# A change to a kernel

A Trainium2 kernel in raw Bass. Each change is traced through the code before it is run; then its result is given, and at the end why.

## The inputs

From the reference program:

~~~python
D_MODEL = 1024
BATCH = 1
SEQ = 512
DEPTH = 1
DEC_BATCH = 8
DEC_SEQ = 1
PAST_LEN = 4096
PAGE_SIZE = 128
MIX_WIDTH = D_MODEL
LRU_WIDTH = MIX_WIDTH // 2
LRU_HEADS = 8
LRU_HEAD_DIM = LRU_WIDTH // LRU_HEADS
CONV_WIDTH = 4
LRU_C = 8.0
MLA_WIDTH = MIX_WIDTH - LRU_WIDTH
MLA_HEADS = 8
QK_NOPE_DIM = 64
QK_ROPE_DIM = 32
QK_HEAD_DIM = QK_NOPE_DIM + QK_ROPE_DIM
V_HEAD_DIM = MLA_WIDTH // MLA_HEADS
Q_LORA_RANK = 256
KV_LORA_RANK = 128
ROPE_THETA = 10000.0
ATTN_SCALE = QK_HEAD_DIM ** -0.5
D_FF = 2816
FFN_CONV_WIDTH = 3
Q_BLOCK = 128
EPS = 1e-6
IN_COLS = 2 * LRU_WIDTH + Q_LORA_RANK + KV_LORA_RANK + QK_ROPE_DIM
IN_SPLITS = (LRU_WIDTH, 2 * LRU_WIDTH, 2 * LRU_WIDTH + Q_LORA_RANK,
             2 * LRU_WIDTH + Q_LORA_RANK + KV_LORA_RANK)
kernel_name = 'hymba_rglru_mla_convffn_adaln_step'
~~~

The reference program's inputs, by name, type and shape:

~~~text
x_prompt: float32 [1, 512, 1024]
x_sample: float32 [8, 1, 1024]
cache_kv_latent: float32 [1, 320, 128, 128]
cache_k_rope: float32 [1, 320, 128, 32]
state_lru_h: float32 [1, 8, 512]
state_lru_conv: float32 [1, 8, 3, 512]
state_ffn_conv: float32 [1, 8, 2, 5632]
page_table: int32 [8, 32]
c_prompt: float32 [1, 1024]
c_sample: float32 [8, 1024]
w_ada: float32 [1, 1024, 6144]
b_ada: float32 [1, 6144]
norm1_g: float32 [1, 1024]
w_in: float32 [1, 1024, 1440]
lru_conv_w: float32 [1, 4, 512]
lru_conv_b: float32 [1, 512]
lru_w_a: float32 [1, 8, 64, 64]
lru_b_a: float32 [1, 512]
lru_w_x: float32 [1, 8, 64, 64]
lru_b_x: float32 [1, 512]
lru_lambda: float32 [1, 512]
q_lora_norm_g: float32 [1, 256]
w_uq: float32 [1, 256, 768]
q_nope_norm_g: float32 [1, 64]
q_rope_norm_g: float32 [1, 32]
kv_lora_norm_g: float32 [1, 128]
k_rope_norm_g: float32 [1, 32]
w_ukv: float32 [1, 128, 1024]
k_nope_norm_g: float32 [1, 64]
lru_out_norm_g: float32 [1, 512]
mla_out_norm_g: float32 [1, 512]
w_o: float32 [1, 1024, 1024]
norm2_g: float32 [1, 1024]
w_up: float32 [1, 1024, 5632]
ffn_conv_w: float32 [1, 3, 5632]
ffn_conv_b: float32 [1, 5632]
w_down: float32 [1, 2816, 1024]
~~~

## The kernel

This version passes the check below. Parts that the changes do not touch are left out, as marked.

~~~python
import math
from contextlib import ExitStack
import concourse.bass as bass
from concourse import mybir
F32 = mybir.dt.float32
FR = mybir.dt.float32r
I32 = mybir.dt.int32
ALU = mybir.AluOpType
ACT = mybir.ActivationFunctionType
AX = mybir.AxisListType
RMAX = bass.bass_isa.ReduceOp.max
P = 128
D = 1024
KT = D // P
NP, NS = 512, 8
T = NP + NS
H = T // 2
LT = 4
# ... lines 19 to 98 left out
class Steps:
    def __init__(self, eng, sem):
        self.eng, self.sem, self.n, self.base = eng, sem, 0, 0
    def did(self, ins):
        ins.then_inc(self.sem, 1)
        self.n += 1
        return self.base + self.n
    def need(self, v):
        self.eng.wait_ge(self.sem, v)
    def seq(self, ins):
        self.need(self.did(ins))
    def enter(self, i, per):
        self.start, self.base, self.n, self.per = self.n, self.n + i * per, 0, per
    def leave(self, laps):
        assert self.n == self.per, (self.n, self.per)
# ... lines 114 to 123 stand in the diff
               "q2", "q3", "w11", "kv0", "kv1"])
# ... lines 125 to 131 stand in the diff
        jobs[name] = slot + 4 * used[slot]
        used[slot] += 1
    for name, slot in PREP_ORDER:
        jobs[name] = slot + 4 * used[slot]
        used[slot] += 1
    return jobs, used
J_IN, USED = number_jobs()
# ... lines 139 to 142 left out
J_ROW += [J_IN[f"r{n}"] for n in range(2, 6)]
J_COL += [J_IN[f"c{n}"] for n in range(2, 6)]
# ... lines 145 to 194 left out
def build(nc, t):
    with ExitStack() as ctx:
        def sb(name, shape, dt=F32):
            return ctx.enter_context(nc.sbuf_tensor(name, shape, dt))
# ... lines 199 to 201 left out
        def sem(name):
            return ctx.enter_context(nc.semaphore(name))
# ... lines 204 to 207 left out
        xT = sb("xT", [P, KT, T])
# ... lines 209 to 211 left out
        sq = sb("sq", [P, KT, T])
        rs = sb("rs", [P, T])
        modT = sb("modT", [P, 48, 9])
        gmod = sb("gmod", [P, KT, 9])
# ... lines 216 to 224 left out
        RW = sb("RW", [P, 12288])
        rb_at = -(-nc.sbuf_base // 32) * 32
        RB = sb("RB", [P, RB_SIZE])
        ring = RW[:, 0:8192].rearrange("p (c k n) -> p c k n", c=4, k=2)
        RA = RW[:, 8256:11328].rearrange("p (c k n) -> p c k n", c=3, k=KT)
        def C(name, w=P, rows=(0, P)):
            return cst[rows[0]:rows[1], CC[name]:CC[name] + w]
        ident, ones = C("ident"), C("ones")
# ... lines 233 to 246 left out
        XC, TI, AA, TA, GG = [RB[:, n:n + LT * T].rearrange("p (t n) -> p t n", t=LT) for n in (2092, 4172, 6252, 9040, 11120)]
# ... lines 248 to 329 left out
        hH, hL = parts_at("normed", [P, KT, T], h_at)
        actH, actL = parts_at("hidden", [P, FT, T], rb_at)
        h2 = RB[:, 2 * FF:2 * FF + KT * T].rearrange("p (k n) -> p k n", k=KT)
        h1 = RB[:, 6252:6252 + 2 * LT * T].rearrange("p (k n) -> p k n", k=KT)
        h1L = nc.alloc_sbuf_tensor_at("input_low", [P, KT, T], FR, offset=rw_at + 4 * 4096)
        wiH, wiL = parts_at("input_weights", [P, 2, KT, P], behind_at)
# ... lines 336 to 346 left out
        y_tok = [RB[:, D * n:D * n + D] for n in range(5)]
        ft_tok = sq[0:10, :, :].rearrange("p k n -> p (k n)")[:, 1536:1536 + 2 * D]
        assert 2 * FT * P <= KT * T + 1536
        def ft_width(n):
            return min(D, 2 * FF - D * n)
        ps = [ctx.enter_context(nc.psum_tensor(f"ps{i}", [P, 2, 512], F32)) for i in range(4)]
        psum_full = [sem(f"psum_full{i}") for i in range(4)]
        psum_free = [sem(f"psum_free{i}") for i in range(4)]
        def halves(j, rows=(0, P)):
            return ps[j % 4][rows[0]:rows[1], :, 0:H]
        def flat(j):
            return ps[j % 4][:, :, :].rearrange("p a b -> p (a b)")
        def two(ap):
            return ap.rearrange("p (a n) -> p a n", a=2)
        s_ident = sem("identity_in")
        s_cst = sem("other_consts_in")
        s_par = sem("params_in")
        s_x = [sem(f"x_in{h}") for h in range(2)]
        s_c = sem("conditions_in")
        s_nsum = sem("squares_added")
# ... lines 367 to 372 stand in the diff
        s_win = [sem(f"w_in_in{i}") for i in range(3)]
        s_bd = sem("gate_weights_in")
        s_bdz = sem("gate_weights_cleared")
        s_out = sem("outputs_stored")
        s_kept = sem("last_rows_stored")
        s_silu = sem("silu_c_done")
        s_sq = sem("squares_done")
        s_rs = sem("rstd_done")
        s_h = sem("normed_done")
# ... lines 382 to 447 left out
        s_wfhi = sem("first_output_weights_high")
        s_wflo = sem("first_output_weights_low")
        s_rhi = sem("recurrent_high")
        s_rlo = sem("recurrent_low")
        s_olr = sem("samples_latent_mix_in_psum")
        s_ol = sem("samples_latent_mix_done")
        s_wihi = sem("input_weights_high")
# ... lines 455 to 461 stand in the diff
        s_fst = sem("ffn_state_in")
        s_cv = sem("conv_done")
        s_ge = sem("gelu_gate_done")
        s_hid = sem("hidden_done")
        s_x2 = sem("x2_done")
        s_xcd = sem("x_conv_used")
        s_wq = sem("query_and_value_weights_in")
# ... lines 469 to 481 left out
        def full(eng, j, lap=0):
            eng.wait_ge(psum_full[j % 4], j // 4 + 1 + lap)
        def claim(eng, j, lap=0):
            if j // 4 >= 1 or not isinstance(lap, int):
                eng.wait_ge(psum_free[j % 4], j // 4 + lap)
        def free_value(j, lap=0):
            return j // 4 + 1 + lap
        def kslot(j):
            return ps[j % 3]
# ... lines 491 to 496 left out
        def bank(name):
            return ps[3][:, BANK[name], :]
# ... lines 499 to 506 left out
        def chunk_used(eng, c):
            if c % 4 == 3:
                full(eng, J_ROW[c // 4])
# ... lines 510 to 514 left out
        @block.sync
        def _(sp):
            x3 = t["x_prompt"].rearrange("b (a p) d -> p (b a) d", p=P)
            sp.dma_start(cst[:, 0:2 * P], t["consts"][:, 0:2 * P]).then_inc(s_ident, 16)
            sp.dma_start(c_tok[0:1, :], t["c_prompt"]).then_inc(s_c, 16)
            sp.dma_start(c_tok[1:9, :], t["c_sample"]).then_inc(s_c, 16)
            sp.dma_start(xs_tok, t["x_sample"].rearrange("b s d -> (b s) d")).then_inc(s_c, 16)
# ... lines 522 to 528 stand in the diff
            wi = t["w_in"].rearrange("l (k p) n -> p (l k) n", p=P)
            def w_in(n):
                m = WIN_ORDER[n]
                at, w = (0, P) if m < 11 else (NOPE, ROPE)
                if n >= 3:
                    sp.wait_ge(s_wilo, n - 2)
                sp.dma_start(RA[:, n % 3, :, at:at + w], wi[:, :, P * m:P * m + w]).then_inc(s_win[n % 3], 16)
            def x_half(h):
                sp.dma_start(x_tok[:, :, D // 2 * h:D // 2 * h + D // 2], x3[:, :, D // 2 * h:D // 2 * h + D // 2]).then_inc(s_x[h], 16)
            for c in range(8):
                if c >= 4:
                    chunk_used(sp, c - 4)
                modulation(c, c % 4, s_ada[c % 4])
# ... lines 542 to 556 stand in the diff
                for e in range(2):
                    sp.dma_start(BD[64 * e:64 * e + 64, g, :, 64 * e:64 * e + 64], w[e]).then_inc(s_bd, 16)
            def query_weights():
                sp.wait_ge(s_xcd, 1)
                sp.dma_start(WQ, t["w_uq"].rearrange("l (k p) n -> p (l k) n", p=P)).then_inc(s_wq, 16)
                sp.dma_start(wv, t["w_ukv"][0].rearrange("p (h n) -> p h n", h=HEADS)[:, :, NOPE:]).then_inc(s_wq, 16)
            for n, chunks in ((3, ()), (4, (2, 3)), (5, (4,)), (6, (5,)), (7, (6, 7)), (8, (8,)), (9, (9,)), (10, (10, 11)),
                              (11, (12,))):
                w_in(n)
                for c in chunks:
                    later_modulation(c)
                if n == 9:
                    query_weights()
            for c in range(13, 16):
                later_modulation(c)
# ... lines 572 to 574 left out
            for a in range(5):
                sp.wait_ge(psum_free[(J_LOUT[a]) % 4], free_value(J_LOUT[a]))
# ... lines 577 to 580 left out
            for a in range(5, 7):
                sp.wait_ge(psum_free[(J_LOUT[a]) % 4], free_value(J_LOUT[a]))
# ... lines 583 to 586 left out
            full(sp, J_COL[5])
# ... lines 588 to 612 left out
            def last_rows(r):
                for j in J_FT[2 * r:2 * r + 2]:
                    sp.wait_ge(psum_free[j % 4], free_value(j))
# ... lines 616 to 628 left out
            for n in range(5):
                sp.wait_ge(psum_free[(J_Y[n]) % 4], free_value(J_Y[n]))
# ... lines 631 to 637 left out
        def _(pool):
            nc.gpsimd.memset(BD[:, :, :, :], 0.0).then_inc(s_bdz, 1)
            def add_squares(first, n, squares, added):
                for k in range(1, n):
# ... lines 642 to 644 left out
                    nc.gpsimd.tensor_tensor(sq[:, first, :], sq[:, first, :], sq[:, first + k, :], ALU.add).then_inc(s_nsum, 1)
            def in_low(n):
                pool.wait_ge(s_wihi, n + 1)
                nc.gpsimd.tensor_tensor(wiL[:, n % 2, :, :], RA[:, n % 3, :, :], wiH[:, n % 2, :, :].bitcast(F32), ALU.subtract).then_inc(s_wilo, 1)
            pool.wait_ge(s_wilo, 2)
# ... lines 650 to 655 left out
            def fetch(dst, src, rows, done):
                nc.gpsimd.indirect_dma_start(dst.rearrange("p c d -> p (c d)"), None, src, bass.IndirectOffsetOnAxis(ap=rows, axis=0)).then_inc(done, 16)
# ... lines 658 to 723 left out
            with pool.Fori(0, FT // 2) as i:
                for e in range(2):
                    for g in range(2):
                        pool.wait_ge(psum_free[(up_job(2 * e + g)) % 4], free_value(up_job(2 * e + g), i))
                        nc.gpsimd.tensor_copy(UT[:, bass.ds(FT * g + 2 * i + e, 1), :], UU[e][:, g, NP:UW]).then_inc(s_ut, 1)
        @block.tensor
        def _(pe):
# ... lines 731 to 733 left out
            def both(j, lhsT, src, start, stop, rows=(0, P), lap=0):
                for h in range(2):
                    last = mm(ps[j % 4][rows[0]:rows[1], h, 0:H], lhsT, src[:, h * H:(h + 1) * H], start=start, stop=stop)
                return last
            def keep_busy(scratch, n):
                for _ in range(n):
                    mm(scratch, ones, cst[:, 0:2 * P], start=True, stop=True)
            spare = ps[3][:, 1, 0:2 * P]
# ... lines 742 to 745 left out
            last.then_inc(psum_full[J_C % 4], 1)
            def turn_x(k):
# ... lines 748 to 753 left out
                tr(flat(j)[:, NP:T], xs_tok[:, P * k:P * k + P], NS).then_inc(psum_full[j % 4], 1)
            def mod_chunk(n, q, arrived):
# ... lines 756 to 759 left out
                for kk in range(2):
                    k = 2 * q + kk
                    for g in range(4):
                        last = mm(flat(j)[32 * g:32 * g + 32, 0:256], cT[:, k, :], ring[:, q if n < 2 else q % 2, kk, 256 * g:256 * g + 256],
                                  start=(k == 0), stop=(k == KT - 1))
                last.then_inc(s_ada_used if q < 3 else psum_full[j % 4], 1)
            def later_chunk(c):
                mod_chunk(2 + c // 4, c % 4, (s_ada2[c % 2], 16 * (c // 2 + 1)))
            def mod_columns(n):
                j = J_COL[n]
                claim(pe, j)
                pe.wait_ge(psum_free[J_ROW[n] % 4], free_value(J_ROW[n]))
                for m in range(2):
                    last = tr(flat(j)[:, P * m:P * m + P], rows_of(n)[:, P * m:P * m + P], P)
                last.then_inc(psum_full[j % 4], 1)
            def norm_sum(j, n, base, first=0):
                claim(pe, j)
                for k in range(n):
                    pe.wait_ge(s_sq, base + k + 1)
                    last = both(j, ones, sq[:, first + k, :], k == 0, k == n - 1)
                last.then_inc(psum_full[j % 4], 1)
            def added_sum(j, tile, nth):
                claim(pe, j)
                pe.wait_ge(s_nsum, nth)
                both(j, ones, sq[:, tile, :], True, True).then_inc(psum_full[j % 4], 1)
            def first_chunk(n, q):
                mod_chunk(n, q, (s_ada[q], 16 * (n + 1)))
            pe.wait_ge(psum_free[J_C % 4], free_value(J_C))
            first_chunk(0, 0)
            first_chunk(0, 1)
            for k in range(4):
                turn_x(k)
            first_chunk(0, 2)
            for k in range(4, KT):
                turn_x(k)
            claim(pe, J_PAR)
            pe.wait_ge(s_par, 16 * 3)
            tr(flat(J_PAR)[:, 0:NROWS], par_rows[0:NROWS, 0, :], NROWS).then_inc(psum_full[J_PAR % 4], 1)
# ... lines 798 to 821 stand in the diff
                return last
            def w_in(n):
                m = WIN_ORDER[n]
                j = J_WIN[m]
                claim(pe, j)
                pe.wait_ge(s_wilo, n + 1)
# ... lines 828 to 836 stand in the diff
            mod_columns(2)
            w_in(5)
            later_chunk(7)
            pe.wait_ge(s_bd, 64)
            for g in range(2):
                for k in range(LT):
                    j = J_GATE[g * LT + k]
                    claim(pe, j)
                    pe.wait_ge(s_xc, k + 1)
                    both(j, BD[:, g, k, :], XC[:, k, :], True, True).then_inc(psum_full[j % 4], 1)
            claim(pe, J_GR)
            pe.wait_ge(s_cst, 16)
            pe.wait_ge(s_gdiag, 1)
            mm(flat(J_GR)[:, 0:ROPE], ones[NOPE:QK, :], gdiag, start=True, stop=True).then_inc(psum_full[J_GR % 4], 1)
            claim(pe, J_WT)
# ... lines 852 to 854 left out
            last.then_inc(psum_full[J_WT % 4], 1)
            w_in(6)
            later_chunk(8)
            later_chunk(9)
            norm_sum(J_NQ, 2, KT)
            w_in(7)
            later_chunk(10)
            mod_columns(3)
            norm_sum(J_NKV, 1, KT + 2, 2)
            w_in(8)
            later_chunk(11)
# ... lines 866 to 868 left out
            claim(pe, j)
            pe.wait_ge(s_sq, KT + 4)
            both(j, C("blk", QK, R)[:, NOPE:QK], sq[NOPE:QK, 3, :], True, True, R).then_inc(psum_full[j % 4], 1)
            w_in(9)
            later_chunk(12)
            later_chunk(13)
            def queries(a):
# ... lines 876 to 881 left out
                last.then_inc(psum_full[j % 4], 1)
            def keys_and_values(a):
# ... lines 884 to 886 left out
                mm(flat(j)[:, 512:1024], kvT[:, P * a:P * a + P], wv, start=True, stop=True).then_inc(psum_full[j % 4], 1)
# ... lines 888 to 894 left out
            last.then_inc(psum_full[J_QS % 4], 1)
# ... lines 896 to 898 left out
            both(j, C("perm", QK, R)[:, NOPE:QK], krT[NOPE:QK, :], True, True, R).then_inc(psum_full[j % 4], 1)
# ... lines 900 to 917 left out
            last.then_inc(psum_full[J_QST % 4], 1)
            def stored_rows(a):
# ... lines 920 to 923 left out
                mm(flat(j)[0:n, KV:KV + ROPE], krT[NOPE:QK, P * a:P * a + n], C("ident", QK, R)[:, NOPE:QK],
                   start=True, stop=True).then_inc(psum_full[j % 4], 1)
            def stored_columns(n, src, c0, w):
# ... lines 927 to 930 left out
                last.then_inc(psum_full[j % 4], 1)
# ... lines 932 to 934 left out
            pe.wait_ge(psum_free[J_WT % 4], free_value(J_WT))
            for h in range(HEADS):
                last = mm(flat(J_QA)[:, NS * h:NS * h + NS], keyT[0:NOPE, P * h:P * h + P], gq8[:, h, :], start=True, stop=True)
            last.then_inc(psum_full[J_QA % 4], 1)
            keys_and_values(3)
            claim(pe, J_SPREAD)
            mm(flat(J_SPREAD)[:, 0:NS * HEADS], C("spread", P, R), QRS[NOPE:QK, :, :], start=True, stop=True).then_inc(psum_full[J_SPREAD % 4], 1)
# ... lines 942 to 948 left out
            both(J_NLRU, ones, lru_sq[:, 0, :], True, True).then_inc(psum_full[J_NLRU % 4], 1)
# ... lines 950 to 1013 left out
            def spread_max(u):
                bclaim("mb", u)
                pe.wait_ge(s_am, u)
                mm(bank("mb")[:, 0:HEADS], ones[0:HEADS, :], dmax, start=True, stop=True).then_inc(is_full("mb"), 1)
# ... lines 1018 to 1092 left out
            def out_products(m, k):
# ... lines 1094 to 1096 left out
                if k == KT - 1:
                    last.then_inc(psum_full[j % 4], 1)
# ... lines 1099 to 1131 left out
            last.then_inc(psum_full[j % 4], 1)
# ... lines 1133 to 1150 left out
            both(J_N2, ones, sq[:, KT - 1, :], False, True).then_inc(psum_full[J_N2 % 4], 1)
# ... lines 1152 to 1157 left out
            last.then_inc(psum_full[j % 4], 1)
            def up_products(e, g, k):
                last = three(up_job(2 * e + g), wuH, wuL, KT * g + k, hH, hL, k, k == 0, k == KT - 1)
                if k == KT - 1:
                    last.then_inc(psum_full[up_job(2 * e + g) % 4], 1)
# ... lines 1163 to 1168 left out
            for k in range(KT):
                pe.wait_ge(s_hlo, KT + k + 1)
# ... lines 1171 to 1185 left out
            for m in range(KT):
# ... lines 1187 to 1195 left out
                last.then_inc(psum_full[j % 4], 1)
                if m % 2 == 1 and m < KT - 1:
                    pe.wait_ge(s_ut, 2 * FT)
                    for n in (m - 1, m):
# ... lines 1200 to 1203 left out
                        last.then_inc(psum_full[j % 4], 1)
            for n in range(5):
                j = J_Y[n]
                w = P if n < 4 else NS
                claim(pe, j)
                for k in range(KT):
                    if n == 0:
                        pe.wait_ge(s_x2, k + 1)
                    last = tr(flat(j)[0:w, P * k:P * k + P], xT[:, k, P * n:P * n + w], P)
                last.then_inc(psum_full[j % 4], 1)
        @block.scalar
        def _(act):
# ... lines 1216 to 1218 left out
            def rstd(j, width, rows=(0, P), lap=0, dst=None):
                full(act, j, lap)
                dst = rs[rows[0]:rows[1], :] if dst is None else dst
                A(two(dst), halves(j, rows), ACT.Ln, bias=epsc[rows[0]:rows[1], :], scale=1.0 / width).then_inc(psum_free[j % 4], 1)
                act.wait_ge(psum_free[j % 4], free_value(j, lap))
                return A(dst, dst, ACT.Exp, scale=-0.5)
# ... lines 1225 to 1229 left out
            A(gmod[:, :, :].rearrange("p k n -> p (k n)"), flat(J_C)[:, 0:72], ACT.Tanh, scale=0.5).then_inc(s_silu, 1)
            nc.scalar.preload_act_table_set("natural_log_exp_and_others")
            for k in range(KT):
                j = J_XT[k]
                act.wait_ge(psum_free[j % 4], free_value(j))
                A(sq[:, k, :], xT[:, k, :], ACT.Square).then_inc(s_sq, 1)
            def in_high(n):
                act.wait_ge(s_win[n % 3], 16 * (n // 3 + 1))
                if n >= 2:
                    full(act, J_WIN[WIN_ORDER[n - 2]])
# ... lines 1240 to 1254 stand in the diff
                in_high(n)
            def latent(m, dst):
                j = J_WIN[m]
                rows = (0, P) if m < 11 else (NOPE, QK)
                full(act, j)
                A(two(dst), halves(j, rows), ACT.Copy).then_inc(psum_free[j % 4], 1)
                act.wait_ge(psum_free[j % 4], free_value(j))
                A(sq[rows[0]:rows[1], m - 8, :], dst, ACT.Square).then_inc(s_sq, 1)
            latent(8, qlT[:, 0, 0:T])
            in_high(6)
            latent(9, qlT[:, 1, 0:T])
            act.wait_ge(s_sp, 3)
            for g, dst in ((0, TA), (1, TI)):
                for k in range(LT):
                    j = J_GATE[g * LT + k]
                    full(act, j)
                    A(two(dst[:, k, :]), halves(j), ACT.Tanh, bias=small[:, 20 + 4 * g + k:21 + 4 * g + k],
                      scale=0.5).then_inc(psum_free[j % 4], 1)
            for k in range(LT):
                act.wait_ge(psum_free[(J_GATE[k]) % 4], free_value(J_GATE[k]))
            full(act, J_WT)
            A(keyT[0:NOPE, :], flat(J_WT)[0:NOPE, :], ACT.Copy).then_inc(psum_free[J_WT % 4], 1)
            in_high(7)
            for k in range(LT):
                v = st.did(A(AA[:, k, :], TA[:, k, :], ACT.Exp, bias=small[:, 32 + k:33 + k], scale=small[:, 32 + k:33 + k]))
            st.need(v)
            for k in range(LT):
                A(TA[:, k, :], TA[:, k, :], ACT.Tanh, bias=small[:, 28 + k:29 + k], scale=small[:, 28 + k:29 + k]).then_inc(s_ta, 1)
            latent(10, kvT[:, :])
            in_high(8)
            nc.scalar.preload_act_table_set("natural_log_exp_and_others")
            rstd(J_NQ, QL, dst=sq[:, 0, :]).then_inc(s_rs, 1)
            latent(11, krT[NOPE:QK, :])
            in_high(9)
            rstd(J_NKV, KV, dst=sq[:, 1, :]).then_inc(s_rs, 1)
            act.wait_ge(s_tiny, 1)
            st.did(A(sq[:, 4:8, :], TA[:, :, :], ACT.Ln, bias=1.0))
            st.seq(A(TA[:, :, :], TA[:, :, :], ACT.Ln))
            act.sem_inc(s_lru, 1)
            def gate_branch(k):
                j = J_WIN[LT + k]
                full(act, j)
                A(two(GG[:, k, :]), halves(j), ACT.Copy).then_inc(psum_free[j % 4], 1)
            gate_branch(0)
            in_high(10)
            rstd(J_KR[0], 1, (NOPE, QK), dst=sq[NOPE:QK, 2, :]).then_inc(s_rs, 1)
            act.wait_ge(s_tiny, 2)
            A(TA[:, :, :], TA[:, :, :], ACT.Exp, scale=0.5).then_inc(s_lru, 1)
# ... lines 1303 to 1307 left out
            def prep_rstd(i, w):
# ... lines 1309 to 1311 left out
                A(r, r, ACT.Exp, scale=-0.5).then_inc(s_prs, 1)
# ... lines 1313 to 1323 left out
            def key_squares(a):
                prep_squares(J_KV[a], key_sq[a % 2], 512)
                A(vtok[:, a, :], flat(J_KV[a])[:, 512:1024], ACT.Copy).then_inc(s_vtok, 1)
# ... lines 1327 to 1330 left out
            for k in range(LT):
                act.wait_ge(psum_free[J_WIN[LT + k] % 4], free_value(J_WIN[LT + k]))
            A(GG[:, :, :], GG[:, :, :], ACT.Gelu_apprx_tanh).then_inc(s_g, 1)
            nc.scalar.preload_act_table_set("natural_log_exp_and_others")
            def stored_rows(a):
# ... lines 1336 to 1338 left out
                A(otok[0:n, a, :], flat(j)[0:n, 0:KV + ROPE], ACT.Copy).then_inc(psum_free[j % 4], 1)
            def stored_columns(n, w):
                j = J_LOUT[5 + n]
                full(act, j)
                A(lout[0:w, n, :], flat(j)[0:w, 0:LW], ACT.Copy).then_inc(psum_free[j % 4], 1)
# ... lines 1344 to 1357 left out
            rstd(J_NLRU, LW).then_inc(s_rs, 1)
# ... lines 1359 to 1361 left out
            def rstd_keys(u):
                e = (u - 1) % 2
                act.wait_ge(s_sqr, KTILES * u)
                A(ssd[e], ssd[e], ACT.Ln, bias=epsc, scale=1.0 / NOPE).then_inc(s_act2, 1)
                act.wait_ge(s_act2, u)
                A(ssd[e], ssd[e], ACT.Exp, scale=-0.5).then_inc(s_drs, 1)
            def probs(u):
                e = (u - 1) % 2
                bfree(act, "mb", u)
                A(snd[e], snd[e], ACT.Exp, scale=SCALE).then_inc(s_dp, 1)
            def latents(u, g):
# ... lines 1373 to 1375 left out
                A(turned[:, g % 3, 4 * P - n:5 * P], kflat(j)[:, 4 * P - n:5 * P], ACT.Copy).then_inc(s_tT, 1)
                A(latH[:, g % 3, 4 * P - n:4 * P], kflat(j)[:, 4 * P - n:4 * P], ACT.Copy).then_inc(key_free[j % 3], 1)
# ... lines 1378 to 1392 left out
            def mixed(u):
# ... lines 1394 to 1398 left out
                A(out[:, 1:3, :], halves_of[VD:2 * VD], ACT.Copy).then_inc(is_free("mix"), 1)
            def unit(u):
                for g in range(NG):
# ... lines 1402 to 1405 left out
                    for n in range(GT[g]):
# ... lines 1407 to 1415 left out
                        A(snd[u % 2][:, HEADS * c:HEADS * c + HEADS].rearrange("p (g h) -> p g h", g=2),
                          kslot(j)[:, :, 4 * NOPE:KWW], ACT.Copy).then_inc(key_free[j % 3], 1)
# ... lines 1418 to 1437 left out
            def recurrent_high(k):
                act.wait_ge(s_mix, LT)
                A(mixed_high[k], hT[:, k, :], ACT.Copy).then_inc(s_rhi, 1)
            def first_high(m):
                bfull(act, "pv", NS - 1)
                act.wait_ge(s_wo[m], 16)
                A(wo_high[m], woR[m], ACT.Copy).then_inc(s_wfhi, 1)
# ... lines 1445 to 1452 left out
            def out_high(m):
# ... lines 1454 to 1456 left out
                A(wo_high[m], woR[m % 3], ACT.Copy).then_inc(s_wohi, 1)
            out_high(2)
            out_high(3)
            act.wait_ge(psum_free[J_VP % 4], free_value(J_VP))
            for k in range(LT):
                A(sq[:, k, :], hT[:, LT + k, :], ACT.Square).then_inc(s_sq, 1)
            act.wait_ge(s_mix, LT)
            rstd(J_NMLA, LW).then_inc(s_rs, 1)
            for k in range(LT, KT):
                act.wait_ge(s_mix, k + 1)
                A(mixed_high[k], hT[:, k, :], ACT.Copy).then_inc(s_mhi, 1)
            def up_high(c, g, loads, before=None, lap=0):
# ... lines 1469 to 1471 left out
                A(wuH[:, KT * g:KT * g + KT, :], wup[:, c, KT * g:KT * g + KT, :], ACT.Copy).then_inc(s_whi, 1)
            for k in range(KT):
# ... lines 1474 to 1476 left out
                A(sq[:, k, :], xT[:, k, :], ACT.Square).then_inc(s_sq, 1)
# ... lines 1478 to 1482 left out
            rstd(J_N2, D).then_inc(s_rs, 1)
            for k in range(KT):
                act.wait_ge(s_hp, KT + k + 1)
                A(hH[:, k, 0:NP], h2[:, k, 0:NP], ACT.Identity, bias=modT[:, 3 * KT + k, 0:1]).then_inc(s_h, 1)
            act.wait_ge(s_pads, 2)
            def evacuate(m, i, e, g):
# ... lines 1489 to 1491 left out
                A(two(UU[e % 2][:, g, 2:UW]), halves(j), ACT.Copy).then_inc(psum_free[j % 4], 1)
            def down_high(m):
# ... lines 1494 to 1498 left out
                for a, b in PIECES:
                    A(wdH[m % 2][:, a:b, :], wdn[:, m % 2, a:b, :], ACT.Copy).then_inc(s_whi, 1)
# ... lines 1501 to 1520 left out
            for m in range(1, KT):
                down_high(m)
                if m >= 3 and m % 2 == 1:
                    if m > 3:
                        act.wait_ge(s_kept, 16 * (m - 3))
                    for n in (m - 3, m - 2):
                        j, w = J_FT[n], ft_width(n)
                        full(act, j)
                        A(ft_tok[:, D * (n % 2):D * (n % 2) + w], flat(j)[0:10, 0:w], ACT.Copy).then_inc(psum_free[j % 4], 1)
            for n in (1, 3):
                j = J_Y[n]
                full(act, j)
                A(y_tok[n], flat(j), ACT.Copy).then_inc(psum_free[j % 4], 1)
        @block.vector
        def _(dve):
            V = nc.vector
            st = Steps(dve, s_dve)
            MUL, ADD, SUB = ALU.mult, ALU.add, ALU.subtract
            def copy_out(j, dst, src, ready=None):
                full(dve, j)
                V.tensor_copy(dst, src).then_inc(psum_free[j % 4], 1)
                dve.wait_ge(psum_free[j % 4], free_value(j))
            def mod_rows(n):
# ... lines 1544 to 1550 stand in the diff
                    ins = V.tensor_tensor(modT[:, m + b:m + 8:2, :], turned[:, b, :, 0:9],
                                          pr("b_ada", m, 8)[:, b:8:2].unsqueeze(2).to_broadcast([P, 4, 9]), ADD)
                    st.did(ins) if b == 0 else ins.then_inc(psum_free[j % 4], 1)
                st.need(st.n)
            st.did(V.memset(small[:, 0:1], EPS))
            st.did(V.memset(small[:, 1:2], 0.0))
            st.did(V.memset(qscale, 1.0))
            st.did(V.memset(qlT[:, :, T:T + 24], 0.0))
            st.seq(V.memset(cT[:, :, :], 0.0))
            dve.wait_ge(s_silu, 1)
            st.seq(V.tensor_scalar(cT[:, :, 0:9], flat(J_C)[:, 0:72].rearrange("p (k n) -> p k n", n=9), 0.5, None, MUL))
            V.scalar_tensor_tensor(cT[:, :, 0:9], gmod[:, :, :], 1.0, cT[:, :, 0:9], ADD, MUL).then_inc(psum_free[J_C % 4], 1)
            def add_square(k):
                dve.wait_ge(s_sq, k + 1)
                if k > 1:
                    dve.wait_ge(s_n1, k - 1)
                V.tensor_tensor(sq[:, 0, :], sq[:, 0, :], sq[:, k, :], ADD).then_inc(s_n1, 1)
            for k in range(KT):
                j = J_XT[k]
                full(dve, j)
                V.tensor_copy(xT[:, k, :], flat(j)[:, 0:T]).then_inc(psum_free[j % 4], 1)
                if k >= 2:
                    add_square(k - 1)
# ... lines 1574 to 1612 stand in the diff
            dve.wait_ge(s_sp, 2)
            u, z, acc, z2 = small[:, 8:12], small[:, 12:16], small[:, 16:20], small[:, 40:44]
            st.seq(V.tensor_scalar(acc, u, 2.0, None, ADD))
            st.seq(V.reciprocal(acc, acc))
            st.seq(V.tensor_tensor(z, u, acc, MUL))
            st.seq(V.tensor_tensor(z2, z, z, MUL))
            st.seq(V.tensor_scalar(acc, z2, 2.0 / 17, 2.0 / 15, MUL, ADD))
            for n in range(6, -1, -1):
                st.seq(V.tensor_tensor(acc, acc, z2, MUL))
                st.seq(V.tensor_scalar(acc, acc, 2.0 / (2 * n + 1), None, ADD))
            st.seq(V.tensor_tensor(acc, acc, z, MUL))
            st.seq(V.tensor_scalar(small[:, 36:40], small[:, 36:40], 0.0, None, ALU.max))
            st.seq(V.tensor_tensor(acc, acc, small[:, 36:40], ADD))
            st.did(V.tensor_scalar(small[:, 28:32], acc, 4.0, None, MUL))
            st.did(V.tensor_scalar(small[:, 32:36], acc, -4.0, None, MUL))
            v = st.did(V.tensor_scalar(small[:, 20:24], pr("lru_b_a", 0, 4), 0.5, None, MUL))
            st.need(v)
            V.tensor_scalar(small[:, 24:28], pr("lru_b_x", 0, 4), 0.5, None, MUL).then_inc(s_sp, 1)
            full(dve, J_WIN[0])
            pads = st.did(V.memset(XX[:, :, 0:3], 0.0))
            for k in range(LT):
# ... lines 1634 to 1636 left out
                dve.wait_ge(psum_free[j % 4], free_value(j))
                if k == 0:
                    st.need(pads)
                for tap in range(4):
                    w = pr("lru_conv_w", 4 * tap + k)
                    x = XX[:, k, tap:tap + NP]
                    if tap == 0:
                        st.seq(V.tensor_scalar(XC[:, k, 0:NP], x, w, pr("lru_conv_b", k), MUL, ADD))
                    else:
                        st.seq(V.scalar_tensor_tensor(XC[:, k, 0:NP], x, w, XC[:, k, 0:NP], MUL, ADD))
                if k == 2:
                    mod_rows(2)
            dec, tmp = XC[:, :, NP:T], AA[:, :, 0:NS]
            for tap in range(4):
# ... lines 1651 to 1654 left out
                ins = V.tensor_tensor(dec, tmp, other, ADD)
# ... lines 1656 to 1665 left out
            V.tensor_scalar(row_of[:, :], page_of[:, :], 4.0, C("quarter", 1), MUL, ADD).then_inc(s_row, 1)
            dve.wait_ge(s_row, 1)
            for n in range(2):
                V.tensor_scalar(half_of[:, n, :], row_of[:, :], 2.0, float(n), MUL, ADD).then_inc(s_row, 1)
# ... lines 1670 to 1676 left out
            for k in range(LT):
                j = J_GATE[LT + k]
                dve.wait_ge(psum_free[j % 4], free_value(j))
            dve.wait_ge(s_xc, 4)
            V.scalar_tensor_tensor(TI[:, :, :], TI[:, :, :], 1.0, XC[:, :, :], ADD, MUL).then_inc(s_xcd, 1)
            dve.wait_ge(s_ta, 4)
            V.tensor_scalar(TA[:, :, :], TA[:, :, :], 1e-18, None, ALU.max).then_inc(s_tiny, 1)
            dve.wait_ge(s_rs, 2)
            for k in range(2):
                V.scalar_tensor_tensor(qlT[:, k, 0:T], qlT[:, k, 0:T], pr("q_lora_norm_g", k), sq[:, 0, :], MUL, MUL).then_inc(s_ql, 1)
            mod_columns(3)
            dve.wait_ge(s_rs, 3)
            V.scalar_tensor_tensor(kvT[:, :], kvT[:, :], pr("kv_lora_norm_g"), sq[:, 1, :], MUL, MUL).then_inc(s_kvn, 1)
            dve.wait_ge(s_lru, 1)
            V.scalar_tensor_tensor(TA[:, :, :], TA[:, :, :], LN2, sq[:, 4:8, :], ADD, SUB).then_inc(s_tiny, 1)
            mod_rows(4)
            dve.wait_ge(s_rs, 4)
            R = (NOPE, QK)
            kr = krT[NOPE:QK, :]
            V.scalar_tensor_tensor(kr, kr, pr("gk", 0, 1, R), sq[NOPE:QK, 2, :], MUL, MUL).then_inc(s_kr, 1)
# ... lines 1697 to 1710 left out
            def prep_queries(i, j, dst, heads, a, done):
# ... lines 1712 to 1719 left out
                dve.sem_inc(psum_free[j % 4], 1)
# ... lines 1721 to 1727 left out
                V.tensor_tensor(x, ta, tb, ADD).then_inc(done, 1)
# ... lines 1729 to 1736 left out
            dve.wait_ge(psum_free[j % 4], free_value(j))
            V.tensor_tensor(kr, kr, qrot[NOPE:QK, :], ADD).then_inc(s_kr, 1)
# ... lines 1739 to 1746 left out
            V.tensor_tensor(TA[:, :, NP:T], TA[:, :, NP:T], TI[:, :, NP:T], ADD).then_inc(s_lrud, 1)
# ... lines 1748 to 1753 left out
            for e in range(2):
                V.tensor_tensor(kwL[:, e, :, 0:4 * NOPE], wk2, kwH[:, e, :, 0:4 * NOPE].bitcast(F32), SUB).then_inc(s_kw, 1)
# ... lines 1756 to 1762 left out
            def key_sums(a):
                dve.wait_ge(s_psq, 6 + a)
                V.tensor_reduce(rr[a % 2][:, 0:HEADS], key_sq[a % 2].rearrange("p (h d) -> p h d", d=NOPE), AX.X, ADD).then_inc(s_prd, 1)
            def prep_keys(a):
# ... lines 1767 to 1769 left out
                V.tensor_tensor(ktok[:, a, :].rearrange("p (h d) -> p h d", d=NOPE), flat(j)[:, 0:512].rearrange("p (h d) -> p h d", d=NOPE),
                                rr[a % 2][:, 0:HEADS].unsqueeze(2).to_broadcast([P, HEADS, NOPE]), MUL).then_inc(s_ktok, 1)
                dve.wait_ge(s_ktok, a + 1)
                dve.sem_inc(psum_free[j % 4], 1)
# ... lines 1774 to 1783 left out
            dve.sem_inc(psum_free[J_QST % 4], 1)
# ... lines 1785 to 1794 left out
            for n in range(4):
                rows = slice(ROPE * n, ROPE * n + ROPE)
                ins = V.tensor_copy(QBD[rows, :, n, :], src[rows, :, :])
                st.did(ins) if n < 3 else ins.then_inc(psum_free[J_SPREAD % 4], 1)
            st.need(st.n)
            dve.wait_ge(psum_free[J_SPREAD % 4], free_value(J_SPREAD))
            dve.sem_inc(s_qbd, 1)
# ... lines 1802 to 1804 left out
            def lru_normed():
                for k in range(LT):
                    V.scalar_tensor_tensor(hT[:, k, :], GG[:, k, :], pr("lru_out_norm_g", k), rs[:, :], MUL, MUL).then_inc(s_mix, 1)
            def by_key(x):
                return x.rearrange("p (c h) -> p c h", h=HEADS)
            def scores_max(u):
# ... lines 1811 to 1815 left out
                V.tensor_tensor(snd[e], snd[e], srd[e], ADD).then_inc(s_sm, 1)
                dve.wait_ge(s_sm, 3 * u - 1)
                last = snd[e][:, HEADS * PAGES:HEADS * KTILES]
                V.tensor_scalar(last, last, C("tail", 1), None, ADD).then_inc(s_sm, 1)
# ... lines 1820 to 1826 left out
            def shift(u):
                e = (u - 1) % 2
                bfull(dve, "mb", u)
                V.tensor_tensor(by_key(snd[e]), by_key(snd[e]), bank("mb")[:, 0:HEADS].unsqueeze(1).to_broadcast([P, KTILES, HEADS]), SUB).then_inc(is_free("mb"), 1)
            def prob_sums(u):
                e = (u - 1) % 2
                dve.wait_ge(s_dp, u)
                V.tensor_reduce(pd[e], snd[e].rearrange("p (c h) -> p h c", h=HEADS), AX.X, ADD).then_inc(s_pd, 1)
# ... lines 1835 to 1838 left out
            def split_queries(u):
# ... lines 1840 to 1843 left out
                V.tensor_tensor(kwL[:, e, :, 4 * NOPE:KWW], q, kwH[:, e, :, 4 * NOPE:KWW].bitcast(F32), SUB).then_inc(s_kwq, 1)
            def row_max(u, name, blocks):
                bfull(dve, name, u)
                at = 0
                for n in blocks:
                    w, c = P * (n + 1), PPOS[n]
                    d = bank(name)[:, at + P * n:at + w]
                    V.tensor_tensor(d, d, C("mask"), ADD).then_inc(s_msk, 1)
# ... lines 1852 to 1861 left out
            def turned_probs(u, name, blocks):
                bfull(dve, name, u)
                at = 0
                for n in blocks:
                    w = P * (n + 1)
                    ins = V.tensor_copy((hpt if u < NS - 1 else hpt_last)[:, 0:n + 1, P * n:P * n + P], bank(name)[:, at:at + w].rearrange("p (a n) -> p a n", n=P))
                    st.did(ins) if n != blocks[-1] else ins.then_inc(is_free(name), 1)
                    at += w
            def unit(u):
                for g in range(NG):
                    for n in range(GT[g]):
# ... lines 1873 to 1876 left out
                        V.tensor_reduce(ssd[e][:, HEADS * c:HEADS * c + HEADS], sqd[c % 3].rearrange("p (m d) -> p m d", d=NOPE),
                                        AX.X, ADD).then_inc(s_sqr, 1)
# ... lines 1879 to 1911 left out
            dve.wait_ge(s_rs, 5)
# ... lines 1913 to 1919 left out
            def low_part(k):
                dve.wait_ge(s_mhi, k - LT + 1)
                V.tensor_tensor(mixed_low[k], hT[:, k, :], mixed_high[k].bitcast(F32), SUB).then_inc(s_mlo, 1)
            def out_low(m):
                dve.wait_ge(s_wohi, m - 1)
                V.tensor_tensor(wo_low[m], woR[m % 3], wo_high[m].bitcast(F32), SUB).then_inc(s_wolo, 1)
# ... lines 1926 to 1934 left out
            dve.wait_ge(s_rs, 6)
            for k in range(LT + 1):
                if k < LT:
                    V.scalar_tensor_tensor(hT[:, LT + k, :], hT[:, LT + k, :], pr("mla_out_norm_g", k), rs[:, :], MUL, MUL).then_inc(s_mix, 1)
                if k > 0:
                    low_part(LT + k - 1)
            def residual(j, m, gate, done, nth):
# ... lines 1942 to 1944 left out
                V.tensor_tensor(d8[:, m, :], ps[j % 4][:, 1, NP - H:H], modT[:, gate + m, 1:9], MUL).then_inc(s_d8, 1)
                v = st.did(V.scalar_tensor_tensor(xT[:, m, 0:H], b0, g, xT[:, m, 0:H], MUL, ADD))
                V.scalar_tensor_tensor(xT[:, m, H:NP], b1, g, xT[:, m, H:NP], MUL, ADD).then_inc(psum_free[j % 4], 1)
                dve.wait_ge(s_d8, nth)
                st.need(v)
                dve.wait_ge(psum_free[j % 4], free_value(j))
                V.tensor_tensor(xT[:, m, NP:T], xT[:, m, NP:T], d8[:, m, :], ADD).then_inc(done, 1)
            def up_low(c, g, nth):
                dve.wait_ge(s_whi, nth)
                V.tensor_tensor(wuL[:, KT * g:KT * g + KT, :], wup[:, c, KT * g:KT * g + KT, :],
                                wuH[:, KT * g:KT * g + KT, :].bitcast(F32), SUB).then_inc(s_wlo, 1)
# ... lines 1956 to 1964 left out
            dve.wait_ge(s_rs, 7)
            def scaled(k):
                V.scalar_tensor_tensor(h2[:, k, 0:NP], xT[:, k, 0:NP], gmod[:, k, 0:1], rs[:, 0:NP], MUL, MUL).then_inc(s_hp, 1)
            def normed_low(k):
                dve.wait_ge(s_h, KT + k + 1)
                V.scalar_tensor_tensor(hL[:, k, 0:NP], h2[:, k, 0:NP], modT[:, 3 * KT + k, 0:1], hH[:, k, 0:NP].bitcast(F32), ADD, SUB).then_inc(s_hlo, 1)
            dec = h2[:, :, NP:T]
# ... lines 1972 to 2066 left out
~~~

## The check

Each version is built for the chip and then run in the instruction-level simulator with its race detector on. The run must end, and the outputs must be finite and agree with the reference within bounds. A version can fail by a data race, a semaphore race, a deadlock, NaN or inf, wrong values, a read of memory that it has not written, or a refusal by the build. The simulator fills memory that was never written with NaN and refuses most reads of bytes that still belong to an earlier tile.

## Change 1, to the kernel above

~~~diff
--- before.py
+++ after.py
@@ -114,10 +114,10 @@
         self.n, self.base = self.start + laps * self.per, 0
 J_C = 0
 J_XT = [2, 3, 4, 6, 7, 8, 10, 11]
-J_ROW = [1, 15]
-J_N1, J_STATE, J_PAR, J_FPAR = 5, 9, 12, 14
-J_COL = [13, 16]
-HIGH_BY_ACT = (1, 3, 5)
+J_ROW = [1, 5]
+J_N1, J_STATE, J_PAR, J_FPAR = 19, 15, 12, 14
+J_COL = [16, 18]
+MOD_BLOCK = [1, 0, 2, 3, 4, 5]
 WIN_ORDER = [0, 1, 2, 3, 8, 9, 10, 11, 4, 5, 6, 7]
 IN_ORDER = (["w0", "r2", "w1", "w2", "w3", "r3", "w4", "c2", "w5"] + [f"g{n}" for n in range(8)]
             + ["gr", "wt", "w6", "r4", "nq", "w7", "c3", "nkv", "w8", "kr0", "w9", "r5", "qs", "kr1", "q0", "q1", "w10", "c4",
@@ -125,7 +125,7 @@
 PREP_ORDER = [("c5", 3), ("qst", 3), ("kv2", 1), ("qa", 3), ("kv3", 2), ("spread", 0), ("l0", 3), ("l1", 0), ("l2", 3), ("l3", 0),
               ("nlru", 1), ("l4", 3), ("l5", 0), ("l6", 3)]
 def number_jobs():
-    used, jobs, n = [J_COL[1] // 4 + 1, 4, 4, 4], {}, 1
+    used, jobs, n = [J_COL[0] // 4 + 1, J_ROW[1] // 4 + 1, J_COL[1] // 4 + 1, J_N1 // 4 + 1], {}, 1
     for name in IN_ORDER:
         slot = 3 if name[0] == "r" else n % 3
         n += name[0] != "r"
@@ -367,6 +367,7 @@
         s_ada = [sem(f"w_ada_in{i}") for i in range(4)]
         s_ada2 = [sem(f"w_ada_second_in{i}") for i in range(4)]
         s_hp = sem("h_scaled")
+        s_shift = sem("norm1_shift_known")
         s_gain = sem("norm1_gains_known")
         s_hq = sem("h_scaled_by_gpsimd")
         s_tiny = sem("mult_argument_done")
@@ -455,7 +456,6 @@
         s_wilo = sem("input_weights_low")
         s_hlo = sem("normed_low")
         s_dec2 = sem("samples_second_normed")
-        s_hha = sem("normed_high_by_scalar")
         s_n1 = sem("first_squares_added")
         s_dec = sem("samples_normed")
         s_wdn = [sem(f"w_down_in{e}") for e in range(2)]
@@ -522,7 +522,7 @@
             wa = t["w_ada"].rearrange("l (k p) n -> p (l k) n", p=P)
             def modulation(c, slot, done):
                 n, q = c // 4, c % 4
-                sp.dma_start(ring[:, slot, :, :], wa[:, 2 * q:2 * q + 2, D * n:D * n + D]).then_inc(done, 16)
+                sp.dma_start(ring[:, slot, :, :], wa[:, 2 * q:2 * q + 2, D * MOD_BLOCK[n]:D * MOD_BLOCK[n] + D]).then_inc(done, 16)
             def later_modulation(c):
                 chunk_used(sp, 4 + c if c < 2 else 6 + c)
                 modulation(8 + c, c % 2, s_ada2[c % 2])
@@ -542,15 +542,15 @@
                 if c == 1:
                     x_half(0)
                     x_half(1)
-                if c == 5:
+                if c == 6:
                     w_in(0)
-                    w_in(1)
+            w_in(1)
+            for c in range(2):
+                later_modulation(c)
             sp.dma_start(wkn[:, :].rearrange("p (h n) -> p h n", h=HEADS),
                          t["w_ukv"][0].rearrange("p (h n) -> p h n", h=HEADS)[:, :, 0:NOPE]).then_inc(s_wkn, 16)
             sp.dma_start(cst[:, 2 * P:NCONST], t["consts"][:, 2 * P:NCONST]).then_inc(s_cst, 16)
             w_in(2)
-            for c in range(2):
-                later_modulation(c)
             sp.wait_ge(s_bdz, 1)
             for g, name in enumerate(("lru_w_a", "lru_w_x")):
                 w = t[name].rearrange("l (t e) i j -> (l e) i t j", e=2)
@@ -798,24 +798,24 @@
             claim(pe, J_FPAR)
             tr(flat(J_FPAR)[:, 0:88], par_rows[0:88, 1, :], 88)
             tr(flat(J_FPAR)[:, 88:176], par_rows[0:88, 2, :], 88).then_inc(psum_full[J_FPAR % 4], 1)
-            first_chunk(0, 3)
-            claim(pe, J_N1)
-            pe.wait_ge(s_n1, KT - 1)
-            both(J_N1, ones, sq[:, 0, :], True, True).then_inc(psum_full[J_N1 % 4], 1)
-            first_chunk(1, 0)
             claim(pe, J_STATE)
             for k in range(LT):
                 tr(flat(J_STATE)[:, 24 * k:24 * k + 24], st_tok[:, P * k:P * k + P], 24)
             for k in range(LT):
                 last = tr(flat(J_STATE)[:, 96 + NS * k:96 + NS * k + NS], h0_tok[:, P * k:P * k + P], NS)
             last.then_inc(psum_full[J_STATE % 4], 1)
-            first_chunk(1, 1)
+            first_chunk(0, 3)
+            claim(pe, J_N1)
+            pe.wait_ge(s_n1, KT - 1)
+            both(J_N1, ones, sq[:, 0, :], True, True).then_inc(psum_full[J_N1 % 4], 1)
             mod_columns(0)
-            first_chunk(1, 2)
-            first_chunk(1, 3)
-            keep_busy(spare, 5)
+            for q in range(4):
+                first_chunk(1, q)
+            row_spare = ps[J_ROW[1] % 4][:, 1, 0:2 * P]
+            keep_busy(row_spare, 5)
             mod_columns(1)
-            keep_busy(spare, 4)
+            keep_busy(row_spare, 4)
+            pe.wait_ge(s_dec, 1)
             def three(j, wH, wL, m, srcH, srcL, k, first, final):
                 for n, (w, src) in enumerate(((wH, srcH), (wH, srcL), (wL, srcH))):
                     last = both(j, w[:, m, :], src[:, k, :], first and n == 0, final and n == 2)
@@ -828,9 +828,11 @@
                 for k in range(KT):
                     if n == 0:
                         pe.wait_ge(s_hlo, k + 1)
+                        if k in (4, 6):
+                            later_chunk(k // 2 - 2)
                     last = three(j, wiH[:, n % 2, :, :], wiL[:, n % 2, :, :], k, hH, h1L, k, k == 0, k == KT - 1)
                 last.then_inc(psum_full[j % 4], 1)
-            for n, chunks in ((0, (0, 1)), (1, (2,)), (2, (3,)), (3, (4, 5)), (4, (6,))):
+            for n, chunks in ((0, ()), (1, (2,)), (2, (3,)), (3, (4, 5)), (4, (6,))):
                 w_in(n)
                 for c in chunks:
                     later_chunk(c)
@@ -1240,15 +1242,12 @@
                 A(wiH[:, n % 2, :, :], RA[:, n % 3, :, :], ACT.Copy).then_inc(s_wihi, 1)
             rstd(J_N1, D).then_inc(s_rs, 1)
             in_high(0)
-            in_high(1)
-            act.wait_ge(s_gain, 1)
+            act.wait_ge(s_shift, 1)
             for k in range(KT):
                 act.wait_ge(s_hp, k + 1)
-                A(h1[:, k, 0:NP], h1[:, k, 0:NP], ACT.Identity, bias=modT[:, k, 0:1], scale=gmod[:, k, 0:1]).then_inc(s_h, 1)
-                if k in HIGH_BY_ACT:
-                    act.wait_ge(s_h, k + 1)
-                    act.wait_ge(s_dec, 1)
-                    A(hH[:, k, :], h1[:, k, :], ACT.Copy).then_inc(s_hha, 1)
+                A(hH[:, k, 0:NP], h1[:, k, 0:NP], ACT.Identity, bias=modT[:, k, 0:1]).then_inc(s_h, 1)
+                if k == 3:
+                    in_high(1)
             act.wait_ge(s_sp, 1)
             A(small[:, 8:12], small[:, 4:8], ACT.Exp, scale=-1.0).then_inc(s_sp, 1)
             for n in range(2, 6):
@@ -1544,7 +1543,7 @@
                 full(dve, J_ROW[n])
                 V.tensor_copy(rows_of(n), flat(J_ROW[n])[:, 0:256]).then_inc(psum_free[J_ROW[n] % 4], 1)
             def mod_columns(n):
-                j, m = J_COL[n], 8 * n
+                j, m = J_COL[n], 8 * MOD_BLOCK[n]
                 full(dve, j)
                 turned = flat(j)[:, 0:2 * P].rearrange("p (b g i) -> p b g i", b=2, g=4)
                 for b in range(2):
@@ -1574,39 +1573,45 @@
             add_square(KT - 1)
             copy_out(J_PAR, par[:, :], flat(J_PAR)[:, 0:NROWS])
             copy_out(J_FPAR, fpar[:, :], flat(J_FPAR)[:, 0:8 * FT])
-            mod_rows(0)
             full(dve, J_STATE)
             st.did(V.tensor_copy(stT[:, :], flat(J_STATE)[:, 0:96]))
             V.tensor_copy(h0T[:, :], flat(J_STATE)[:, 96:128]).then_inc(psum_free[J_STATE % 4], 1)
+            mod_rows(0)
             mod_columns(0)
-            dve.wait_ge(s_rs, 1)
-            for k in range(KT):
-                V.tensor_tensor(h1[:, k, 0:NP], xT[:, k, 0:NP], rs[:, 0:NP], MUL).then_inc(s_hp, 1)
-            for n in range(2):
-                dve.wait_ge(s_wihi, n + 1)
-                V.tensor_tensor(wiL[:, n, :, :], RA[:, n, :, :], wiH[:, n, :, :].bitcast(F32), SUB).then_inc(s_wilo, 1)
-            dec = h1[:, :, NP:T]
-            v = st.did(V.tensor_tensor(dec, xT[:, :, NP:T], rs[:, NP:T].unsqueeze(1).to_broadcast([P, KT, NS]), MUL))
-            mod_rows(1)
-            mod_columns(1)
-            st.need(v)
-            for n in range(2):
-                dve.wait_ge(psum_free[J_COL[n] % 4], free_value(J_COL[n]))
+            dve.wait_ge(psum_free[J_COL[0] % 4], free_value(J_COL[0]))
             V.scalar_tensor_tensor(gmod[:, :, :], modT[:, KT:2 * KT, :], 1.0,
                                    pr("norm1_g", 0, KT).unsqueeze(2).to_broadcast([P, KT, 9]), ADD, MUL).then_inc(s_gain, 1)
             dve.wait_ge(s_gain, 1)
-            st.seq(V.tensor_tensor(dec, dec, gmod[:, :, 1:9], MUL))
-            V.tensor_tensor(dec, dec, modT[:, 0:KT, 1:9], ADD).then_inc(s_dec, 1)
-            dve.wait_ge(s_dec, 1)
-            def split_normed(whole, low, base, by_act=()):
-                for k in range(KT):
-                    if k in by_act:
-                        dve.wait_ge(s_hha, by_act.index(k) + 1)
-                    else:
-                        dve.wait_ge(s_h, base + k + 1)
-                        st.seq(V.tensor_copy(hH[:, k, :], whole[:, k, :]))
-                    V.tensor_tensor(low[:, k, :], whole[:, k, :], hH[:, k, :].bitcast(F32), SUB).then_inc(s_hlo, 1)
-            split_normed(h1, h1L, 0, HIGH_BY_ACT)
+            def scaled_input(k):
+                V.scalar_tensor_tensor(h1[:, k, 0:NP], xT[:, k, 0:NP], gmod[:, k, 0:1], rs[:, 0:NP], MUL, MUL).then_inc(s_hp, 1)
+            def input_low(k):
+                dve.wait_ge(s_h, k + 1)
+                V.scalar_tensor_tensor(h1L[:, k, 0:NP], h1[:, k, 0:NP], modT[:, k, 0:1], hH[:, k, 0:NP].bitcast(F32), ADD, SUB).then_inc(s_hlo, 1)
+            def in_low(n):
+                dve.wait_ge(s_wihi, n + 1)
+                V.tensor_tensor(wiL[:, n, :, :], RA[:, n, :, :], wiH[:, n, :, :].bitcast(F32), SUB).then_inc(s_wilo, 1)
+            dve.wait_ge(s_rs, 1)
+            dec = h1[:, :, NP:T]
+            for k in range(2):
+                scaled_input(k)
+            st.seq(V.tensor_tensor(dec, xT[:, :, NP:T], rs[:, NP:T].unsqueeze(1).to_broadcast([P, KT, NS]), MUL))
+            v = st.did(V.tensor_tensor(dec, dec, gmod[:, :, 1:9], MUL))
+            for k in range(2, 4):
+                scaled_input(k)
+            mod_rows(1)
+            in_low(0)
+            mod_columns(1)
+            st.need(v)
+            dve.wait_ge(psum_free[J_COL[1] % 4], free_value(J_COL[1]))
+            dve.sem_inc(s_shift, 1)
+            st.seq(V.tensor_tensor(dec, dec, modT[:, 0:KT, 1:9], ADD))
+            st.seq(V.tensor_copy(hH[:, :, NP:T], dec))
+            V.tensor_tensor(h1L[:, :, NP:T], dec, hH[:, :, NP:T].bitcast(F32), SUB).then_inc(s_dec, 1)
+            for k in range(KT):
+                input_low(k)
+                if k + 4 < KT:
+                    scaled_input(k + 4)
+            in_low(1)
             lam = pr("lru_lambda", 0, 4)
             st.seq(V.tensor_scalar(small[:, 36:40], lam, -1.0, None, MUL))
             V.tensor_tensor(small[:, 4:8], small[:, 36:40], lam, ALU.max).then_inc(s_sp, 1)
~~~

### Trace

1. Hunks in order, without judgement.
- Job numbers: J_ROW [1,5], J_N1 19, J_STATE 15, J_COL [16,18], new MOD_BLOCK; HIGH_BY_ACT goes.
- number_jobs: new starting `used` per PSUM slot.
- Semaphores: s_shift added, s_hha dropped.
- SP: modulation columns through MOD_BLOCK; w_in(0) at c==6, then w_in(1), later chunks 0 and 1, wkn, cst, w_in(2).
- PE: STATE before first_chunk(0,3), N1 after it, columns 0 before row 1, keep_busy on ps[1] bank 1, a wait on s_dec, later chunks 0 and 1 inside w_in(0).
- Scalar: hH written by Identity with bias; in_high(1) moved to k==3.
- Vector: mod_columns at 8*MOD_BLOCK[n]; STATE before mod_rows(0); gains known early; scaled_input, input_low and in_low replace the old split.

2. PSUM numbering. Slot 0 holds 0,4,8,12,16 (5 jobs); slot 1 holds 1,5 (2); slot 2 holds 2,6,10,14,18 (5); slot 3 holds 3,7,11,15,19 (5). The new `used` gives 16//4+1=5, 5//4+1=2, 18//4+1=5, 19//4+1=5. No gap, no duplicate. r2 becomes 3+4*5=23, w0 becomes 1+4*2=9, w1 becomes 2+4*5=22, w2 becomes 20. Does anything later rely on the old totals? The lines that derive jobs from USED (139 to 142, 145 to 194) are left out; the printed `full`, `claim` and `free_value` are functions of j and lap, not of USED.

3. PE order per slot against claims. PAR 12, FPAR 14, then STATE 15 claims psum_free[3]>=3 (XT 11 copied). first_chunk(0,3) ends row 0. N1 claims psum_free[3]>=4, which the h0T copy supplies. COL 16 claims psum_free[0]>=4 (PAR copied) and waits psum_free[1]>=1. ROW 5 needs psum_free[1]>=1, from mod_rows(0). COL 18 needs psum_free[2]>=4 (FPAR) and psum_free[1]>=2. Vector order is XT, squares, PAR, FPAR, STATE, mod_rows(0), mod_columns(0), which matches, so there is no cycle. ACT waits psum_full[3]>=5 for N1 and frees to 5; that increment is ordered after the fourth, because the PE claimed at 4.

4. STATE's operands. st_tok and h0_tok are read sooner now. The last DMA wait before them is `pe.wait_ge(s_par, 16 * 3)`. Which loads feed s_par is left out. The waits that used to lie between (s_ada, s_n1) cover other buffers, so they would not have ordered these loads either, unless through the left-out code.

5. keep_busy. row_spare is ps[1][:,1,0:256], bank 1 of slot 1. Row 1's products lie in `flat(j)[..., 0:256]`, bank 0, which mod_rows(1) reads. The Trainium skill's PSUM page makes a collision a matter of the same bank and quadrant; these are different banks, and `start=True` clears bits in bank 1 only. The old spare, ps[3] bank 1, would now meet ACT's read of N1 in `halves`; the printed calls have moved away from it. The later w0 in ps[1] comes from the same engine and starts with its own start=True matmul.

6. SP. Chunk 4 waits chunk 0, and chunk 7 waits `full(J_ROW[0])`. later_modulation(0) loads ring slot 0 after chunk 4 is used, later_modulation(1) loads slot 1 after chunk 5. PE reaches those after mod_columns(0), which needs nothing from the SP entries behind them: w_in(0) and w_in(1) have n<3 and wait on nothing. w_in(3) waits s_wilo>=1, w_in(4) waits s_wilo>=2; both come from Vector. later_modulation(2) waits chunk 8, used at k==4 of w_in(0), which needs s_ada2[0]>=16, already issued. No circle.

7. Blocks. n=0 loads columns D*1 and writes modT[8:16] with b_ada from 8, the scale that gmod reads as modT[:, KT:2*KT]. n=1 fills modT[0:8], the shift. Blocks 2 to 5 are unchanged, and the last chunk gives n=(8+15)//4=5, inside the list. Does gmod see both interleaved halves? `st.need(st.n)` covers b==0 and `psum_free[0]>=5` covers b==1.

8. Overlap of h1L. It starts at word 4096 of RW and takes 8*520=4160 words, up to 8256, so it lies over ring slots 2 and 3 and ends where RA starts. Can it be written while chunks 6 and 7 are still read? Its first write follows mod_rows(1), which waits `full(dve, J_ROW[1])`, incremented by chunk 7's last matmul; the Trainium skill's tensor page has matmuls complete in program order, so chunk 6 is done too. Later chunks use `q % 2`, slots 0 and 1 only. Clear of each other.

9. Vector and ACT pipeline. Vector scales k=0,1, then dec, then 2,3: s_hp=4. It then does mod_rows(1), in_low(0) (needs s_wihi 1, which ACT gives before waiting s_shift), mod_columns(1), waits psum_free[2]>=5 and increments s_shift. ACT k=0 to 3 needs s_hp 1 to 4: present. After k==3 in_high(1) waits only its load. ACT k=4 needs s_hp 5, given after input_low(0), which needs s_h 1. Middle: input_low(3) then scaled_input(7), s_hp=8. Last: input_low(7) needs s_h 8, then in_low(1) needs s_wihi 2. It finishes. Totals s_hp 8, s_h 8, s_hlo 8 fit the later `KT + k + 1` waits.

10. Same-engine hazards, since the Trainium skill's Vector page says DRAIN does not make a read-after-write safe. scaled_input reads gmod after `wait_ge(s_gain, 1)`, and rs after s_rs. The first dec step is `st.seq`; the multiply's v is covered by `st.need(v)`; the add and the hH copy are `seq`. input_low reads h1[k], written on the same engine, but s_h>=k+1 implies that ACT had seen s_hp>=k+1. The shift read by ACT follows s_shift, and that sem_inc stands behind the waits on both halves of modT. A sequencer increment is no completion signal for earlier work by itself; here mod_columns' `need(st.n)` and the psum_free wait precede it.

11. Coverage of hH and h1L. Columns 0:512 come from ACT and input_low, columns 512:520 from the two tail operations before s_dec. PE waits s_dec>=1 once, then s_hlo>=k+1. `both` reads 0:260 and 260:520, all written. Values: h1=(x*gain)*rs, hH is h1+shift rounded, and low is (h1+shift)-hH. That is the old split with the products reordered. The scaled h1 no longer carries the shift; no printed later line reads it in the first norm.

12. later_chunk inside w_in(0). It writes r2 in ps[3] bank 0 while w0 accumulates in ps[1]; the has_written bits are per bank and quadrant, so w0's sum survives. The r2 claim is psum_free[3]>=5, already given by rstd(J_N1).

13. Weights. in_low(1) makes s_wilo 2 before Pool's first in_low, held by `pool.wait_ge(s_wilo, 2)`; the two sources are ordered. in_high(2) waits full(w0), and w_in(1) on PE waits s_wilo>=2.

14. h1 against its aliases AA and TA. Vector's use of AA follows its own last reads behind the `st.seq` waits in between, and ACT's TA write follows gate matmuls that need s_xc. ACT's last h1 read is covered through Vector: input_low(7) waits s_h>=8 before Vector increments s_sp, and ACT waits s_sp before its TA write.

15. Forecast. No fault follows from the printed lines. The riskiest new access is the h1L tail write over ring slots 2 and 3, closed by `full(dve, J_ROW[1])` in mod_rows(1). What remains open is the left-out job arithmetic and what s_par counts. A pass is expected.

Verdict before the run: it passes the check (chance of passing: 83 in 100).

### Result

The version passed the check.

## Why change 1 passed

A near version failed with a data race:

~~~text
PsumBankConflict: PSUM bank conflict (core 0): PE WRITE(ps3) and the earlier Activation READ(ps3) both use PSUM bank 7, partitions 0-31, and nothing orders them: the earlier instruction is Activation instruction #14 and engine PE is only synchronized with Activation instructions through #13.
Prior Instruction I-7315 : ACT Activation wait:S[psum_full3]>=5 out=[dt.float32@rs_set:[[520, 128], [1, 520]]] in=[dt.float32@ps3_set:[[1024, 128], [512, 2], [1, 260]], dt.float32@small_set:[[64, 128], [1, 1]], 0.0009765625, 0] func=ActivationFunctionType.Ln  update:S[psum_free3]++1
[cut]
~~~

From that version to this one:

~~~diff
--- before.py
+++ after.py
@@ -812,7 +812,8 @@
             for q in range(4):
                 first_chunk(1, q)
-            keep_busy(spare, 5)
+            row_spare = ps[J_ROW[1] % 4][:, 1, 0:2 * P]
+            keep_busy(row_spare, 5)
             mod_columns(1)
-            keep_busy(spare, 4)
+            keep_busy(row_spare, 4)
             pe.wait_ge(s_dec, 1)
             def three(j, wH, wL, m, srcH, srcL, k, first, final):
~~~

The change puts the first norm's sum at `J_N1` = 19, which is slot 3, so ACT reads it from both banks of `ps[3]` through `halves` in `rstd(J_N1, D)`. The PE's first five filler matmuls run at about that time, and nothing makes them wait for that read. The last four come after `mod_columns(1)`, whose wait on `mod_rows(1)`'s copy already puts them behind `s_rs` and so behind the read. The old filler target is `spare = ps[3][:, 1, 0:2 * P]`, the second bank of the same slot.

The near version kept `keep_busy(spare, 5)` and `keep_busy(spare, 4)`. Its message names a PE write to ps3, bank 7, partitions 0-31, against ACT's Ln that waits `psum_full3` >= 5 and increments `psum_free3`. 19 // 4 + 1 = 5, so that Ln is the first norm's. The PE had synchronised with ACT only through instruction #13, and the Ln is #14.

This version aims the filler at `row_spare = ps[J_ROW[1] % 4][:, 1, 0:2 * P]`, bank 1 of `ps[1]`. Job 5 is the slot's user then: its products and the copy in `mod_rows(1)` stay in columns 0 to 255 of `flat`, bank 0. No engine reads `row_spare`'s bank until `w0` (job 9), whose matmuls start afresh. The rule, two engines on one bank and quadrant need an order, comes from the message and the Trainium skill's PSUM page.

On a chip. No chip run of this version is shown, and a pass in the simulator leaves that open.

The trace in hindsight. The forecast was right. Step 5 decided it: it saw that the old spare "would now meet ACT's read of N1" and that the new target is another bank, which is the near version's failure exactly. Step 15 ranks the `h1L` write over the ring as riskiest instead, though the near failure lay in the filler's bank; that write is closed by `full(dve, J_ROW[1])`. Steps 2 and 4 rested on left-out job arithmetic and on what feeds `s_par`; the pass settles both doubts in the simulator.

To carry over. When a PSUM job moves to another slot, check every scratch or filler matmul that writes that slot's banks without a claim, bank by bank, against the new job's readers on other engines.
